# Gated attention block with three head types, output projection and layer norm

A Trainium2 kernel in Tile, and a series of changes to it. Each change is traced through the code, then its result is given.

Input `x` is transposed through the identity into `xh` and `xl`, a rounded part and its remainder, and most products are three matmuls over such pairs. Sixteen projection groups of eight weight chunks run on the tensor engine into the four `pj` PSUM banks, with `load_chunk` fetching and splitting chunks two ahead. Each chunk spans four units of a clock, and `at_unit` hangs the attention steps of the sixteen heads (stick-breaking, differential, forgetting) on those units, so they are issued between projection products. The gated head outputs take over the `h` and `l` slots of `kx`, and four output groups with a residual and `layer_norm` finish. `keep_in_program_order` fixes the tensor engine's order, and slot releases and tracked dependencies order everything else.

## The inputs

The reference program's inputs, by name, type and shape:

~~~text
x: float32 [1, 512, 2048]
w_in: float32 [1, 2048, 8198]
b_f: float32 [1, 6]
diff_lambda: float32 [1, 4, 64]
diff_subln_g: float32 [1, 128]
w_out: float32 [1, 2048, 2048]
ln_g: float32 [1, 2048]
ln_b: float32 [1, 2048]
~~~

## The kernel

This version passes the check below.

~~~python
import math
from contextlib import ExitStack
import concourse.bass as bass
import concourse.tile as tile
from concourse import mybir
from concourse._compat import with_exitstack
from concourse.masks import make_identity
F32 = mybir.dt.float32
F32R = mybir.dt.float32r
AF = mybir.ActivationFunctionType
ALU = mybir.AluOpType
AX = mybir.AxisListType
P = 128
S = 512
D = 2048
NT = S // P
NK = D // P
KC = 2
HD = 128
NF, NS, ND = 6, 6, 4
FW, SW, DW = NF * HD, NS * HD, ND * HD
O_FQ, O_FK, O_FV, O_FG = 0, FW, 2 * FW, 3 * FW
O_SQ = 4 * FW
O_SK, O_SV, O_SG = O_SQ + SW, O_SQ + 2 * SW, O_SQ + 3 * SW
O_DQ = O_SQ + 4 * SW
O_DK, O_DV, O_DG = O_DQ + DW, O_DQ + 2 * DW, O_DQ + 3 * DW
O_FF = O_DQ + 4 * DW
BIG = 1.0e30
ALPHA = 2.0 ** 0.25
LAM_INIT = 0.8 - 0.6 * math.exp(-0.3 * 0)
LN_EPS = 1e-5
SUB_EPS = 1e-5
PSUM = bass.MemoryType.PSUM
ORDER = list(range(NF, NF + NS + ND)) + list(range(NF))
def head_cols(h):
    if h < NF:
        base, w, j = 0, FW, h
    elif h < NF + NS:
        base, w, j = O_SQ, SW, h - NF
    else:
        base, w, j = O_DQ, DW, h - NF - NS
    return tuple(base + i * w + j * HD for i in range(4))
def runs(cols):
    out = []
    for i, c in enumerate(cols):
        if out and out[-1][1] + out[-1][2] == c:
            out[-1][2] += HD
        else:
            out.append([i * HD, c, HD])
    return out
UNITS = NK // KC * 4
AHEAD = 2
@with_exitstack
def trunk(ctx, tc, x, w_in, b_f, lam_p, subln_g, w_out, ln_g, ln_b, out):
    nc = tc.nc
    V, A, G, T = nc.vector, nc.scalar, nc.gpsimd, nc.tensor
    xf = x[0]
    w1 = w_in[0].rearrange("(kt p) c -> p kt c", p=P)
    w2 = w_out[0].rearrange("(kt p) c -> p kt c", p=P)
    of = out[0]
    const = ctx.enter_context(tc.tile_pool(name="const", bufs=1))
    wpool = ctx.enter_context(tc.tile_pool(name="wpool", bufs=2))
    kx = ctx.enter_context(tc.tile_pool(name="kx", bufs=1))
    dram = ctx.enter_context(tc.tile_pool(name="dram", bufs=1, space=bass.MemoryType.DRAM))
    ps_p = ctx.enter_context(tc.tile_pool(name="ps_p", bufs=1, space=PSUM))
    ps_a = ctx.enter_context(tc.tile_pool(name="ps_a", bufs=1, space=PSUM))
    def psL(name):
        return ps_a.tile([P, 512], F32, tag="L", bufs=2, name=name)
    def psT(name):
        return ps_a.tile([P, 512], F32, tag="T", bufs=1, name=name)
    def psO(name):
        return ps_a.tile([P, 512], F32, tag="O", bufs=1, name=name)
    def mm(ps, lhs, rhs, start, stop):
        tc.keep_in_program_order(T.matmul(ps, lhs, rhs, start=start, stop=stop))
    def transpose(dst, src, idt):
        tc.keep_in_program_order(T.transpose(dst, src, idt))
    def mm3(ps, ah, al, bh, bl, first, last):
        mm(ps, ah, bh, first, False)
        mm(ps, ah, bl, False, False)
        mm(ps, al, bh, False, last)
    def split(hi, lo, src, scale=None):
        if scale is None:
            A.copy(hi, src)
            V.tensor_tensor(out=lo, in0=src, in1=hi.bitcast(F32), op=ALU.subtract)
        else:
            A.activation(hi, src, AF.Copy, scale=scale)
            V.scalar_tensor_tensor(out=lo, in0=src, scalar=scale, in1=hi.bitcast(F32),
                                   op0=ALU.mult, op1=ALU.subtract)
    A.preload_act_table_set("natural_log_exp_and_others")
    groups = []
    for quad in range(4):
        hq = ORDER[4 * quad:4 * quad + 4]
        for kind in ("qk", "v", "qk", "g"):
            if kind == "qk":
                hs = hq[:2] if len(groups) % 4 == 0 else hq[2:]
                cols = [head_cols(h)[0] for h in hs] + [head_cols(h)[1] for h in hs]
            else:
                hs = hq
                cols = [head_cols(h)[2 if kind == "v" else 3] for h in hs]
            groups.append((kind, hs, cols))
    NG = len(groups)
    NJ = NK // KC
    chunks = [(w1, g, j) for g in range(NG) for j in range(NJ)]
    chunks += [(w2, g, j) for g in range(NG, NG + 4) for j in range(NJ)]
    ready = {}
    RES = (NG + 3) * NJ + NJ // 2
    def load_chunk(n):
        w, g, j = chunks[n]
        raw = wpool.tile([P, KC, 512], F32, tag="raw", bufs=4, name=f"raw{n}")
        if w is w1:
            for dst, src, wd in runs(groups[g][2]):
                nc.sync.dma_start(raw[:, :, dst:dst + wd], w[:, j * KC:(j + 1) * KC, src:src + wd])
        else:
            k0, c0 = ORDER[j * KC], (g - NG) * 512
            nc.sync.dma_start(raw, w[:, k0:k0 + KC, c0:c0 + 512])
        if n < RES:
            hi = wpool.tile([P, KC, 512], F32R, tag="whi", bufs=3, name=f"whi{n}")
            lo = wpool.tile([P, KC, 512], F32R, tag="wlo", bufs=3, name=f"wlo{n}")
        else:
            hi = fin.tile([P, KC, 512], F32R, name=f"whi{n}")
            lo = fin.tile([P, KC, 512], F32R, name=f"wlo{n}")
        split(hi, lo, raw)
        ready[n] = (hi, lo)
    events = {}
    clock = [0]
    def at_unit(u, fn):
        events.setdefault(u, []).append(fn)
    def tick():
        for fn in events.pop(clock[0], ()):
            fn()
        clock[0] += 1
    def run_group(g, acc, product, evac, after_chunk=None):
        for j in range(NJ):
            n = g * NJ + j
            for c in range(4):
                if c == 0 and n + AHEAD < len(chunks) and n + AHEAD not in ready:
                    load_chunk(n + AHEAD)
                tick()
                for k in range(KC):
                    product(ready[n], k, j * KC + k, c)
                if j == NJ - 1:
                    evac(c, acc[c])
            del ready[n]
            if after_chunk is not None:
                after_chunk(j)
    ident = const.tile([P, P], F32, name="ident")
    make_identity(nc, ident)
    ones32 = const.tile([P, P], F32, name="ones32")
    V.memset(ones32, 1.0)
    onesr = const.tile([P, P], F32R, name="onesr")
    V.tensor_copy(onesr, ones32)
    xh = [kx.tile([P, S], F32R, tag=f"h{kt}", name=f"xh{kt}") for kt in range(NK)]
    xl = [kx.tile([P, S], F32R, tag=f"l{kt}", name=f"xl{kt}") for kt in range(NK)]
    mh, ml = {}, {}
    mixd = dram.tile([NK, P, S], F32, name="mixd")
    cd = dram.tile([NF, S], F32, name="cd")
    with ExitStack() as actx:
        at = actx.enter_context(tc.tile_pool(name="at", bufs=1))
        def wk(name):
            return at.tile([P, S], F32, tag="wk", bufs=8, name=name)
        def st(name):
            return at.tile([P, 1], F32, tag="st", bufs=24, name=name)
        xv = xf.rearrange("(tb p) c -> p tb c", p=P)
        xraw = []
        def load_x(c):
            xr = at.tile([P, NT, 512], F32, tag=("pth", "ptl")[c % 2], name=f"xr{c}")
            c0 = 0
            for wd in (128, 128, 256) if c == 0 else (256, 256):
                nc.scalar.dma_start(xr[:, :, c0:c0 + wd], xv[:, :, c * 512 + c0:c * 512 + c0 + wd])
                c0 += wd
            xraw.append(xr)
        def transpose_x(kt):
            c, s = divmod(kt, 4)
            pt = (psL, psL, psT, psO)[s](f"xt{kt}")
            for tb in range(NT):
                transpose(pt[:, tb * P:(tb + 1) * P], xraw[c][:, tb, s * P:(s + 1) * P], ident)
            split(xh[kt], xl[kt], pt)
        rel = const.tile([P, S], F32, name="rel")
        cmask = const.tile([P, S], F32, name="cmask")
        lam = const.tile([P, 1], F32, name="lam")
        g8 = const.tile([P, 1], F32, name="g8")
        def constants():
            G.iota(rel, pattern=[[-1, S]], base=S - P, channel_multiplier=1,
                   allow_small_or_imprecise_dtypes=True)
            V.memset(cmask, 0.0)
            G.affine_select(out=cmask[:, S - P:], in_=cmask[:, S - P:], pattern=[[-1, P]], base=0,
                            channel_multiplier=1, compare_op=ALU.is_ge, fill=BIG)
            lp = const.tile([P, 4, 64], F32, name="lp")
            nc.gpsimd.dma_start(lp, lam_p[0].rearrange("a b -> (a b)").partition_broadcast(P))
            lpp = const.tile([P, 2, 64], F32, name="lpp")
            V.tensor_mul(lpp, lp[:, 0::2, :], lp[:, 1::2, :])
            ls = const.tile([P, 2], F32, name="ls")
            V.tensor_reduce(out=ls, in_=lpp, op=ALU.add, axis=AX.X)
            le = const.tile([P, 2], F32, name="le")
            A.activation(le, ls, AF.Exp)
            V.tensor_sub(lam, le[:, 0:1], le[:, 1:2])
            V.tensor_scalar_add(lam, lam, LAM_INIT)
            nc.gpsimd.dma_start(g8, subln_g.rearrange("a d -> d a"))
            V.tensor_scalar_mul(g8, g8, 1.0 - LAM_INIT)
        ncq = const.tile([P, NT, NF], F32, name="ncq")
        ff = {}
        def ff_start():
            wf = at.tile([P, NK, NF], F32, name="wf")
            nc.gpsimd.dma_start(wf, w1[:, :, O_FF:O_FF + NF])
            bfc = at.tile([NF, 1], F32, name="bfc")
            nc.gpsimd.dma_start(bfc, b_f.rearrange("a h -> h a"))
            wfs = at.tile([P, NK, 32 + NF], F32R, tag="pth", bufs=1, name="wfs")
            wz = at.tile([P, NK // 2, 32 + NF], F32, tag="wk", bufs=8, name="wz")
            V.memset(wz, 0.0)
            for i in range(2):
                V.tensor_copy(wfs[:, i * NK // 2:(i + 1) * NK // 2], wz)
            split(wfs[:, :, :NF], wfs[:, :, 32:], wf)
            ff.update(w=wfs, b=bfc)
        def ff_products(k0):
            wfs = ff["w"]
            if k0 == 0:
                ff["ps"] = psO("ffps")
            ps = ff["ps"]
            for kt in range(k0, k0 + 4):
                if kt == 0:
                    mm(ps[:32 + NF], wfs[:, kt, :], xh[kt], True, False)
                mm(ps[:NF], wfs[:, kt, :NF], xl[kt], False, False)
                if kt > 0:
                    mm(ps[:32 + NF], wfs[:, kt, :], xh[kt], False, kt == NK - 1)
            if k0 + 4 < NK:
                return
            u = wk("ffu")[:NF]
            A.activation(u, ps[:NF], AF.Identity, bias=ff["b"])
            V.tensor_tensor(out=u, in0=u, in1=ps[32:32 + NF], op=ALU.add)
            e = wk("ffe")[:NF]
            A.activation(e, u, AF.Abs)
            A.activation(e, e, AF.Exp, scale=-1.0)
            A.activation(e, e, AF.Ln, bias=1.0)
            V.scalar_tensor_tensor(out=e, in0=u, scalar=0.0, in1=e, op0=ALU.min, op1=ALU.subtract)
            c = at.tile([P, S], F32, tag="mx", bufs=4, name="ffc")[:NF]
            V.tensor_tensor_scan(out=c, data0=e, data1=e, initial=0.0, op0=ALU.add, op1=ALU.min)
            nc.sync.dma_start(cd, c)
            ff["c"] = c
        def ff_end():
            c = ff["c"]
            pc = psT("cqps")
            for i in range(NT):
                transpose(pc[:, i * NF:(i + 1) * NF], c[:, i * P:(i + 1) * P], ident[:NF, :NF])
            A.activation(ncq.rearrange("p i h -> p (i h)"), pc[:, :NT * NF], AF.Copy, scale=-1.0)
        qs, ks, vt, mixed = {}, {}, {}, {}
        def evac_qk(hs):
            h0 = hs[0]
            fox, sb = h0 < NF, NF <= h0 < NF + NS
            scale = HD ** -0.5 if sb else (-(HD ** -0.5) if fox else -((HD // 2) ** -0.5))
            def evac(c, ps):
                h = hs[c % 2]
                if not (fox or sb):
                    evac_diff(c, h, ps, scale)
                    return
                d, nm = (qs, "q") if c < 2 else (ks, "k")
                hi = at.tile([P, S], F32R, tag=f"{nm}h{c % 2}", name=f"{nm}h{h}")
                lo = at.tile([P, S], F32R, tag=f"{nm}l{c % 2}", name=f"{nm}l{h}")
                split(hi, lo, ps, scale if c < 2 else None)
                d[h] = (hi, lo)
            return evac
        def evac_diff(c, h, ps, scale):
            s = c % 2
            top, bot = slice(0, 64), slice(64, P)
            if c < 2:
                a = at.tile([P, S], F32R, tag=f"qh{s}", name=f"qa{h}")
                b = at.tile([P, S], F32R, tag=f"ql{s}", name=f"qb{h}")
                for tl, hr, lr in ((a, top, bot), (b, bot, top)):
                    A.activation(tl[hr], ps[hr], AF.Copy, scale=scale)
                    V.scalar_tensor_tensor(out=tl[lr], in0=ps[hr], scalar=scale,
                                           in1=tl[hr].bitcast(F32), op0=ALU.mult, op1=ALU.subtract)
                qs[h] = (a, b)
            else:
                a = at.tile([P, S], F32R, tag=f"kh{s}", name=f"ka{h}")
                b = at.tile([P, S], F32R, tag=f"kx{s}", name=f"kb{h}")
                lo = at.tile([P, S], F32R, tag=f"kl{s}", name=f"kl{h}")
                for tl, hr, lr in ((a, top, bot), (b, bot, top)):
                    A.copy(tl[hr], ps[hr])
                    V.tensor_tensor(out=lo[hr], in0=ps[hr], in1=tl[hr].bitcast(F32), op=ALU.subtract)
                    A.copy(tl[lr], ps[hr])
                ks[h] = (a, b, lo)
        def evac_v(q):
            def evac(t, ps):
                hi = at.tile([P, 512], F32R, tag=f"vh{t}", name=f"vh{q}_{t}")
                lo = at.tile([P, 512], F32R, tag=f"vl{t}", name=f"vl{q}_{t}")
                split(hi, lo, ps)
                vt[q, t] = (hi, lo)
            return evac
        def evac_g(hs):
            def evac(c, ps):
                h = hs[c]
                e = wk(f"ge{h}")
                A.activation(e, ps, AF.Exp, scale=-1.0)
                s = at.tile([P, S], F32, tag=f"g{c}", name=f"g{h}")
                A.copy(s, ps)
                V.tensor_scalar_add(e, e, 1.0)
                for i in range(NT):
                    V.reciprocal(e[:, i * P:(i + 1) * P], e[:, i * P:(i + 1) * P])
                G.tensor_tensor(out=s, in0=s, in1=e, op=ALU.mult)
                gt[h] = s
                if h in mixed:
                    gate(h)
            return evac
        gt = {}
        def gate(h):
            mx = mixed[h]
            kt = ORDER.index(h)
            if kt < NK - 4:
                G.tensor_tensor(out=mx, in0=mx, in1=gt[h], op=ALU.mult)
                nc.sync.dma_start(mixd[kt], mx)
            else:
                V.tensor_mul(mx, mx, gt[h])
                into_slot(kt, mx)
        def into_slot(kt, src):
            mh[kt] = kx.tile([P, S], F32R, tag=f"h{kt}", name=f"mh{kt}")
            ml[kt] = kx.tile([P, S], F32R, tag=f"l{kt}", name=f"ml{kt}")
            split(mh[kt], ml[kt], src)
        def load_mix(kt):
            mr = wpool.tile([P, S], F32, tag="mr", bufs=2, name=f"mr{kt}")
            nc.scalar.dma_start(mr, mixd[kt])
            into_slot(kt, mr)
        pt_of = {}
        def qk_block(ps, h, i):
            n = (i + 1) * P
            bs = slice(i * P, (i + 1) * P)
            (qh, ql), (kh, kl) = qs[h], ks[h]
            mm3(ps[:, :n], qh[:, bs], ql[:, bs], kh[:, :n], kl[:, :n], True, True)
        def qk_diff(ps, h, i, c):
            n = (i + 1) * P
            bs = slice(i * P, (i + 1) * P)
            rows = slice(64 * c, 64 * c + 64)
            q, k, kl = qs[h][c], ks[h][c], ks[h][2]
            mm(ps[:, :n], q[:, bs], k[:, :n], True, False)
            mm(ps[:, :n], q[rows, bs], kl[rows, :n], False, True)
        def softmax_exp(ps, dt_, i, nm):
            n = (i + 1) * P
            u = wk(f"u{nm}")
            m = st(f"m{nm}")
            V.tensor_tensor_reduce(out=u[:, :n], in0=ps[:, :n], in1=dt_, op0=ALU.add, op1=ALU.min,
                                   scale=1.0, scalar=3.0e38, accum_out=m)
            sm = st(f"s{nm}")
            A.activation(u[:, :n], u[:, :n], AF.Exp, bias=m, scale=-1.0, accum_out=sm)
            r = st(f"r{nm}")
            V.reciprocal(r, sm)
            return u, r
        def fox_weights(h, i, aux):
            n = (i + 1) * P
            nm = f"{h}_{i}"
            if i == 0:
                aux["cb"] = at.tile([P, S], F32, tag="cb", bufs=1, name=f"cb{h}")
                nc.gpsimd.dma_start(aux["cb"], cd[h].partition_broadcast(P))
            dt_ = wk(f"d{nm}")
            A.activation(dt_[:, :n], aux["cb"][:, :n], AF.Identity, bias=ncq[:, i, h:h + 1])
            G.affine_select(out=dt_[:, i * P:n], in_=dt_[:, i * P:n], pattern=[[-1, P]], base=0,
                            channel_multiplier=1, compare_op=ALU.is_ge, fill=BIG)
            ps = psL(f"l{nm}")
            qk_block(ps, h, i)
            p, r = softmax_exp(ps, dt_[:, :n], i, nm)
            V.tensor_scalar_mul(p[:, :n], p[:, :n], r)
            return p
        def sb_weights(h, i, aux):
            n = (i + 1) * P
            nm = f"{h}_{i}"
            ps = psL(f"l{nm}")
            qk_block(ps, h, i)
            z = ps[:, :n]
            e = wk(f"e{nm}")
            ev = e[:, :n]
            A.activation(ev, z, AF.Abs)
            A.activation(ev, ev, AF.Exp, scale=-1.0)
            A.activation(ev, ev, AF.Ln, bias=1.0)
            V.scalar_tensor_tensor(out=ev, in0=z, scalar=0.0, in1=ev, op0=ALU.max, op1=ALU.add)
            G.affine_select(out=e[:, i * P:n], in_=e[:, i * P:n], pattern=[[-1, P]], base=-1,
                            channel_multiplier=1, compare_op=ALU.is_ge, fill=0.0)
            rv = wk(f"rs{nm}")
            V.tensor_tensor_scan(out=rv[:, :n][:, ::-1], data0=ev[:, ::-1], data1=ev[:, ::-1],
                                 initial=0.0, op0=ALU.add, op1=ALU.max)
            V.tensor_tensor(out=rv[:, :n], in0=z, in1=rv[:, :n], op=ALU.subtract)
            G.affine_select(out=rv[:, i * P:n], in_=rv[:, i * P:n], pattern=[[-1, P]], base=-1,
                            channel_multiplier=1, compare_op=ALU.is_ge, fill=-BIG)
            A.activation(rv[:, :n], rv[:, :n], AF.Exp)
            return rv
        def diff_weights(h, i, aux):
            n = (i + 1) * P
            if i == 0:
                slope = 2.0 ** (-8.0 * (h - NF - NS + 1) / ND)
                aux["eb"] = at.tile([P, S], F32, tag="cb", bufs=1, name=f"eb{h}")
                V.scalar_tensor_tensor(out=aux["eb"], in0=rel, scalar=slope, in1=cmask,
                                       op0=ALU.mult, op1=ALU.add)
            pr = []
            for c in range(2):
                ps = psL(f"l{h}_{i}_{c}")
                qk_diff(ps, h, i, c)
                pr.append(softmax_exp(ps, aux["eb"][:, S - n:], i, f"{h}_{i}_{c}"))
            (p0, r0), (p1, r1) = pr
            V.tensor_mul(r1, r1, lam)
            V.tensor_scalar_mul(p1[:, :n], p1[:, :n], r1)
            V.scalar_tensor_tensor(out=p0[:, :n], in0=p0[:, :n], scalar=r0, in1=p1[:, :n],
                                   op0=ALU.mult, op1=ALU.subtract)
            return p0
        def transpose_w(h, i, w):
            if i == 0:
                pt_of[h] = (at.tile([P, NT, S], F32R, tag="pth", bufs=1, name=f"pth{h}"),
                            at.tile([P, NT, S], F32R, tag="ptl", bufs=1, name=f"ptl{h}"))
            pth, ptl = pt_of[h]
            pt = psT(f"pt{h}_{i}")
            for kb in range(i + 1):
                transpose(pt[:, kb * P:(kb + 1) * P], w[:, kb * P:(kb + 1) * P], ident)
            src = pt[:, :(i + 1) * P].rearrange("p (kb q) -> p kb q", q=P)
            split(pth[:, :i + 1, i * P:(i + 1) * P], ptl[:, :i + 1, i * P:(i + 1) * P], src)
        def weighted_v(h, aux):
            o = psO(f"o{h}")
            pth, ptl = pt_of[h]
            pos = ORDER.index(h)
            hc = slice((pos % 4) * P, (pos % 4 + 1) * P)
            for kb in range(NT):
                vh, vl = vt[pos // 4, kb]
                q = slice(kb * P, S)
                mm3(o[:, q], vh[:, hc], vl[:, hc], pth[:, kb, q], ptl[:, kb, q],
                    kb == 0, kb == NT - 1)
            mx = at.tile([P, S], F32, tag="mx", bufs=4, name=f"mx{h}")
            A.copy(mx, o)
            if not NF + NS <= h:
                mixed[h] = mx
                if h in gt:
                    gate(h)
                return
            sq = wk(f"sq{h}")
            A.activation(sq, o, AF.Square)
            sqh = at.tile([P, S], F32R, tag="sqh", name=f"sqh{h}")
            sql = at.tile([P, S], F32R, tag="sql", name=f"sql{h}")
            split(sqh, sql, sq)
            aux.update(mx=mx, sq=(sqh, sql))
        def sub_norm(h, aux):
            ss = psO(f"ss{h}")
            mm(ss, onesr, aux["sq"][0], True, False)
            mm(ss, onesr, aux["sq"][1], False, True)
            v = wk(f"v{h}")
            V.tensor_scalar(out=v, in0=ss, scalar1=1.0 / HD, scalar2=SUB_EPS, op0=ALU.mult, op1=ALU.add)
            y, t = wk(f"ry{h}"), wk(f"rt{h}")
            rsqrt(v, y, t)
            mx = aux["mx"]
            V.scalar_tensor_tensor(out=mx, in0=mx, scalar=g8, in1=y, op0=ALU.mult, op1=ALU.mult)
            mixed[h] = mx
            if h in gt:
                gate(h)
        def rsqrt(v, y, t):
            A.activation(y, v, AF.Ln)
            A.activation(y, y, AF.Exp, scale=-0.5)
            V.tensor_mul(t, y, y)
            V.scalar_tensor_tensor(out=t, in0=t, scalar=-0.5, in1=v, op0=ALU.mult, op1=ALU.mult)
            V.scalar_tensor_tensor(out=y, in0=t, scalar=1.5, in1=y, op0=ALU.add, op1=ALU.mult)
        def attend(h, u0, every, lag):
            weights = fox_weights if h < NF else sb_weights if h < NF + NS else diff_weights
            aux, ws = {}, {}
            def scores(i):
                ws[i] = weights(h, i, aux)
            for i in range(NT):
                at_unit(u0 + i * every, lambda i=i: scores(i))
                at_unit(u0 + i * every + lag, lambda i=i: transpose_w(h, i, ws.pop(i)))
            u = u0 + (NT - 1) * every + lag + 2
            at_unit(u, lambda: weighted_v(h, aux))
            if h >= NF + NS:
                at_unit(u + 5, lambda: sub_norm(h, aux))
        for n, h in enumerate(ORDER):
            w = n + 1
            if n < 14:
                attend(h, w * UNITS + (9 if n % 4 == 0 else 3), 6, 8)
            else:
                attend(h, 15 * UNITS + (3, 13)[n - 14], 3, 5)
        load_x(0)
        load_chunk(0)
        load_x(1)
        transpose_x(0)
        transpose_x(1)
        load_chunk(1)
        at_unit(5, lambda: load_x(2))
        at_unit(13, lambda: load_x(3))
        for kt in range(2, NK):
            at_unit(kt // 2 * 4 - 4 + 2 * (kt % 2), lambda kt=kt: transpose_x(kt))
        at_unit(5, constants)
        at_unit(24, ff_start)
        for k0 in range(0, NK, 4):
            at_unit(UNITS + 2 + k0 // 2, lambda k0=k0: ff_products(k0))
        at_unit(UNITS + 20, ff_end)
        for g, (kind, hs, cols) in enumerate(groups):
            acc = [ps_p.tile([P, 512], F32, tag=f"pj{c}", name=f"p{g}_{c}") for c in range(4)]
            def product_T(wp, k, kt, c, acc=acc):
                cs = slice(c * P, (c + 1) * P)
                mm3(acc[c], wp[0][:, k, cs], wp[1][:, k, cs], xh[kt], xl[kt], kt == 0, kt == NK - 1)
            def product_N(wp, k, kt, c, acc=acc):
                ts = slice(c * P, (c + 1) * P)
                mm3(acc[c], xh[kt][:, ts], xl[kt][:, ts], wp[0][:, k, :], wp[1][:, k, :],
                    kt == 0, kt == NK - 1)
            evac = {"qk": evac_qk, "g": evac_g}[kind](hs) if kind != "v" else evac_v(g // 4)
            late = None
            if g == NG - 1:
                def late(j):
                    for kt in range(j * KC, (j + 1) * KC):
                        if kt < NK - 4:
                            load_mix(kt)
            run_group(g, acc, product_N if kind == "v" else product_T, evac, late)
        for u in sorted(events):
            for fn in events.pop(u):
                fn()
    fin = ctx.enter_context(tc.tile_pool(name="fin", bufs=1))
    yt = []
    for t in range(NT):
        y = fin.tile([P, D], F32, name=f"y{t}")
        nc.scalar.dma_start(y, xf[t * P:(t + 1) * P, :])
        yt.append(y)
    gb = fin.tile([P, D], F32, name="gb")
    nc.gpsimd.dma_start(gb, ln_g[0].partition_broadcast(P))
    bb = fin.tile([P, D], F32, name="bb")
    nc.gpsimd.dma_start(bb, ln_b[0].partition_broadcast(P))
    stt = [fin.tile([P, 8, 6], F32, name=f"stt{t}") for t in range(NT)]
    def y_evac(t, c, ps):
        n = ps.shape[-1]
        ysl = yt[t][:, c * 256:c * 256 + n]
        V.scalar_tensor_tensor(out=ysl, in0=ysl, scalar=ALPHA, in1=ps, op0=ALU.mult, op1=ALU.add)
        for i in range(n // 256):
            V.bn_stats(out=stt[t][:, c + i, :], in_=ysl[:, i * 256:(i + 1) * 256])
    def layer_norm(t):
        y = yt[t]
        mv = fin.tile([P, 2], F32, name=f"mv{t}")
        V.bn_aggr(out=mv, in_=stt[t])
        v = fin.tile([P, 1], F32, name=f"lv{t}")
        V.tensor_scalar_add(v, mv[:, 1:2], LN_EPS)
        r = fin.tile([P, 1], F32, name=f"lr{t}")
        tt = fin.tile([P, 1], F32, name=f"lt{t}")
        A.activation(r, v, AF.Ln)
        A.activation(r, r, AF.Exp, scale=-0.5)
        V.tensor_mul(tt, r, r)
        V.scalar_tensor_tensor(out=tt, in0=tt, scalar=-0.5, in1=v, op0=ALU.mult, op1=ALU.mult)
        V.scalar_tensor_tensor(out=r, in0=tt, scalar=1.5, in1=r, op0=ALU.add, op1=ALU.mult)
        nm_ = fin.tile([P, 1], F32, name=f"ln{t}")
        V.scalar_tensor_tensor(out=nm_, in0=mv[:, 0:1], scalar=-1.0, in1=r, op0=ALU.mult, op1=ALU.mult)
        for cg in (3, 0, 1, 2):
            cs = slice(cg * 512, (cg + 1) * 512)
            if cg == 3:
                A.activation(y[:, cs], y[:, cs], AF.Identity, bias=nm_, scale=r)
                G.tensor_tensor(out=y[:, cs], in0=y[:, cs], in1=gb[:, cs], op=ALU.mult)
                G.tensor_tensor(out=y[:, cs], in0=y[:, cs], in1=bb[:, cs], op=ALU.add)
            else:
                V.scalar_tensor_tensor(out=y[:, cs], in0=y[:, cs], scalar=mv[:, 0:1], in1=gb[:, cs],
                                       op0=ALU.subtract, op1=ALU.mult)
                V.scalar_tensor_tensor(out=y[:, cs], in0=y[:, cs], scalar=r, in1=bb[:, cs],
                                       op0=ALU.mult, op1=ALU.add)
            nc.sync.dma_start(of[t * P:(t + 1) * P, cs], y[:, cs])
    def out_product(wp, k, kt, t, c0, ps):
        ts = slice(t * P, (t + 1) * P)
        cs = slice(c0, c0 + ps.shape[-1])
        mm3(ps, mh[kt][:, ts], ml[kt][:, ts], wp[0][:, k, cs], wp[1][:, k, cs], kt == 0, kt == NK - 1)
    for g in range(NG, NG + 3):
        acc = [ps_p.tile([P, 512], F32, tag=f"pj{t}", name=f"p{g}_{t}") for t in range(NT)]
        run_group(g, acc, lambda wp, k, kt, t: out_product(wp, k, kt, t, 0, acc[t]),
                  lambda t, ps: y_evac(t, 2 * (g - NG), ps))
    g = NG + 3
    acc = [[(0, ps_p.tile([P, 512], F32, tag=f"pj{t}", name=f"p{g}_{t}"))] for t in range(NT)]
    acc[-1] = [(0, acc[-1][0][1][:, :256]), (256, psT("p_end")[:, :256])]
    for j in range(NJ // 2):
        n = g * NJ + j
        for i in (n + AHEAD, NJ // 2 + n + j // 2 + 2):
            if i < len(chunks) and i not in ready:
                load_chunk(i)
        for t in range(NT):
            for c0, ps in acc[t]:
                for k in range(KC):
                    out_product(ready[n], k, j * KC + k, t, c0, ps)
    for n in range(RES, len(chunks)):
        if n not in ready:
            load_chunk(n)
    for t in range(NT):
        for c0, ps in acc[t]:
            for j in range(NJ // 2, NJ):
                for k in range(KC):
                    out_product(ready[g * NJ + j], k, j * KC + k, t, c0, ps)
            y_evac(t, 6 + c0 // 256, ps)
        layer_norm(t)
_INS = ["x", "w_in", "b_f", "diff_lambda", "diff_subln_g", "w_out", "ln_g", "ln_b"]
_OUTS = [((1, S, D), "float32")]
def kernel(**inputs):
    import numpy as _np
    import concourse.bacc as _bacc
    import concourse.tile as _tile
    from concourse import mybir as _mybir
    from concourse.bass_utils import run_bass_kernel_spmd as _run
    nc = _bacc.Bacc("TRN2", target_bir_lowering=False, num_devices=1)
    arrays, args = {}, []
    for name in _INS:
        a = _np.ascontiguousarray(inputs[name])
        arrays[f"in_{name}_dram"] = a
        args.append(nc.dram_tensor(f"in_{name}_dram", a.shape, _mybir.dt.from_np(a.dtype), kind="ExternalInput").ap())
    for i, (shape, dtype) in enumerate(_OUTS):
        dt = _mybir.dt.from_np(_np.dtype(dtype))
        args.append(nc.dram_tensor(f"out_{i}_dram", shape, dt, kind="ExternalOutput").ap())
    with _tile.TileContext(nc, schedule_with_timeline_sim=True) as tc:
        trunk(tc, *args)
    r = _run(nc, [arrays], core_ids=[0])
    return r.results[0]["out_0_dram"]
~~~

## The check

Each version is built for the chip and then run in the instruction-level simulator with its race detector on. The run must end, and the outputs must be finite and agree with the reference within bounds. A version can fail by a data race (a PSUM bank conflict among them), a semaphore race, a deadlock, NaN or inf, wrong values, a read of memory that it has not written, or a refusal by the build. The simulator fills memory that was never written with NaN and refuses most reads of bytes that still belong to an earlier tile. Tile gives a tile its slot at its first write; tiles of one tag take their slots in the order in which the code first writes them, while other ready work may be reordered; a deadlock over slots is found when the kernel is built.

## Change 1, to the kernel above

~~~diff
--- before.py
+++ after.py
@@ -49,6 +49,8 @@
             out.append([i * HD, c, HD])
     return out
 UNITS = NK // KC * 4
+WARM = 5
+NRES = 3
 AHEAD = 2
 @with_exitstack
 def trunk(ctx, tc, x, w_in, b_f, lam_p, subln_g, w_out, ln_g, ln_b, out):
@@ -103,7 +105,7 @@
     chunks = [(w1, g, j) for g in range(NG) for j in range(NJ)]
     chunks += [(w2, g, j) for g in range(NG, NG + 4) for j in range(NJ)]
     ready = {}
-    RES = (NG + 3) * NJ + NJ // 2
+    RES = (NG + 3) * NJ + NRES
     def load_chunk(n):
         w, g, j = chunks[n]
         raw = wpool.tile([P, KC, 512], F32, tag="raw", bufs=4, name=f"raw{n}")
@@ -132,7 +134,16 @@
     def run_group(g, acc, product, evac, after_chunk=None):
         for j in range(NJ):
             n = g * NJ + j
-            for c in range(4):
+            if n == 0:
+                load_chunk(AHEAD)
+                for k in range(KC):
+                    if k > 0:
+                        transpose_x(k)
+                    for c in range(4):
+                        if k == KC - 1:
+                            tick()
+                        product(ready[n], k, k, c)
+            for c in range(4) if n > 0 else ():
                 if c == 0 and n + AHEAD < len(chunks) and n + AHEAD not in ready:
                     load_chunk(n + AHEAD)
                 tick()
@@ -147,6 +158,9 @@
     make_identity(nc, ident)
     ones32 = const.tile([P, P], F32, name="ones32")
     V.memset(ones32, 1.0)
+    warm = psO("warm")
+    for _ in range(WARM):
+        mm(warm[:, :P], ones32, ones32, True, True)
     onesr = const.tile([P, P], F32R, name="onesr")
     V.tensor_copy(onesr, ones32)
     xh = [kx.tile([P, S], F32R, tag=f"h{kt}", name=f"xh{kt}") for kt in range(NK)]
@@ -164,11 +178,12 @@
         xraw = []
         def load_x(c):
             xr = at.tile([P, NT, 512], F32, tag=("pth", "ptl")[c % 2], name=f"xr{c}")
-            c0 = 0
-            for wd in (128, 128, 256) if c == 0 else (256, 256):
-                nc.scalar.dma_start(xr[:, :, c0:c0 + wd], xv[:, :, c * 512 + c0:c * 512 + c0 + wd])
-                c0 += wd
             xraw.append(xr)
+            if c > 0:
+                x_part(c, 0, 256)
+                x_part(c, 256, 512)
+        def x_part(c, c0, c1):
+            nc.sync.dma_start(xraw[c][:, :, c0:c1], xv[:, :, c * 512 + c0:c * 512 + c1])
         def transpose_x(kt):
             c, s = divmod(kt, 4)
             pt = (psL, psL, psT, psO)[s](f"xt{kt}")
@@ -464,19 +479,29 @@
         for n, h in enumerate(ORDER):
             w = n + 1
             if n < 14:
-                attend(h, w * UNITS + (9 if n % 4 == 0 else 3), 6, 8)
+                attend(h, w * UNITS + (13 if n % 4 == 0 else 3), 6, 8)
             else:
                 attend(h, 15 * UNITS + (3, 13)[n - 14], 3, 5)
         load_x(0)
-        load_chunk(0)
+        x_part(0, 0, 128)
+        first = wpool.tile([P, KC, 512], F32, tag="raw", bufs=4, name="raw0")
+        hi = wpool.tile([P, KC, 512], F32R, tag="whi", bufs=3, name="whi0")
+        lo = wpool.tile([P, KC, 512], F32R, tag="wlo", bufs=3, name="wlo0")
+        ready[0] = (hi, lo)
+        for k in range(KC):
+            for dst, src, wd in runs(groups[0][2]):
+                nc.sync.dma_start(first[:, k, dst:dst + wd], w1[:, k, src:src + wd])
+            if k == 0:
+                x_part(0, 128, 256)
+                transpose_x(0)
+            split(hi[:, k], lo[:, k], first[:, k])
+        x_part(0, 256, 512)
+        load_chunk(1)
         load_x(1)
-        transpose_x(0)
-        transpose_x(1)
-        load_chunk(1)
         at_unit(5, lambda: load_x(2))
         at_unit(13, lambda: load_x(3))
         for kt in range(2, NK):
-            at_unit(kt // 2 * 4 - 4 + 2 * (kt % 2), lambda kt=kt: transpose_x(kt))
+            at_unit(kt // 2 * 4 - 2 + kt % 2, lambda kt=kt: transpose_x(kt))
         at_unit(5, constants)
         at_unit(24, ff_start)
         for k0 in range(0, NK, 4):
@@ -557,9 +582,9 @@
     g = NG + 3
     acc = [[(0, ps_p.tile([P, 512], F32, tag=f"pj{t}", name=f"p{g}_{t}"))] for t in range(NT)]
     acc[-1] = [(0, acc[-1][0][1][:, :256]), (256, psT("p_end")[:, :256])]
-    for j in range(NJ // 2):
+    for j in range(NRES):
         n = g * NJ + j
-        for i in (n + AHEAD, NJ // 2 + n + j // 2 + 2):
+        for i in (n + AHEAD, n + AHEAD + j + 1):
             if i < len(chunks) and i not in ready:
                 load_chunk(i)
         for t in range(NT):
@@ -571,7 +596,7 @@
             load_chunk(n)
     for t in range(NT):
         for c0, ps in acc[t]:
-            for j in range(NJ // 2, NJ):
+            for j in range(NRES, NJ):
                 for k in range(KC):
                     out_product(ready[g * NJ + j], k, j * KC + k, t, c0, ps)
             y_evac(t, 6 + c0 // 256, ps)
~~~

The start now runs warm-up matmuls, loads `x` and chunk 0 in pieces on `nc.sync`, interleaves chunk 0's products with `transpose_x`, moves some event units, and keeps five final chunks in `fin`. Two things are to be checked: whether every `transpose_x(kt)` is issued before the products reading `xh[kt]` and before its `pth` or `ptl` slot is retaken, and whether the larger `fin` fits in SBUF.

`load_x(0)` only makes `xr0`; `x_part` fills columns 0 to 255 before `transpose_x(0)` and the rest right after the start loop. Chunk 0 runs its `k = 0` products after `transpose_x(0)` and its `k = 1` products after `transpose_x(1)`, ticking units 0 to 3. The other blocks come at `kt // 2 * 4 - 2 + kt % 2`: blocks 2j and 2j+1 at units 4j-2 and 4j-1, while chunk j's products begin at unit 4j. In `pth`, `xr0` is last read at unit 3 and `xr2` loads at 5; `xr2` is last read at 19 and `wfs` comes at 24. In `ptl`, `xr1` is last read at 11 and `xr3` loads at 13. A head at offset 13 runs `weighted_v` at offset 41, before the next head's first `transpose_w` at 43 retakes both slots. The `warm` matmuls precede `transpose_x(3)`, the next user of `O`. Every order holds.

`fin` opens after `at` closes. `RES` is 155, so five chunks take 40,960 B per partition, four `y` tiles 32,768, `gb` and `bb` 16,384, and the statistics 1,408: 91,520 B. `const`, `wpool` and `kx` hold 7,392 + 45,056 + 65,536 B of 208 KiB, leaving about 95,008 B, so `fin` fits.

Verdict: it passes the check.

Result: the version passed the check.

## Change 2, to the kernel above

~~~diff
--- before.py
+++ after.py
@@ -171,6 +171,8 @@
             xraw.append(xr)
         def transpose_x(kt):
             c, s = divmod(kt, 4)
+            if s == 0:
+                load_x(c)
             pt = (psL, psL, psT, psO)[s](f"xt{kt}")
             for tb in range(NT):
                 transpose(pt[:, tb * P:(tb + 1) * P], xraw[c][:, tb, s * P:(s + 1) * P], ident)
@@ -473,8 +475,6 @@
         transpose_x(0)
         transpose_x(1)
         load_chunk(1)
-        at_unit(5, lambda: load_x(2))
-        at_unit(13, lambda: load_x(3))
         for kt in range(2, NK):
             at_unit(kt // 2 * 4 - 4 + 2 * (kt % 2), lambda kt=kt: transpose_x(kt))
         at_unit(5, constants)
~~~

`transpose_x` now calls `load_x(c)` at the first block of each column group, and the two events that loaded groups 2 and 3 are removed. Two things are to be checked: whether `xraw[c]` is the tile holding column group `c` at every transpose, and whether each `load_x` can take its `pth` or `ptl` slot without waiting on work queued behind it.

The start still calls `load_x(0)` and `load_x(1)`, and `load_x` ends in `xraw.append(xr)`. `transpose_x(0)` then has `s == 0` and calls `load_x(0)` again, so `xraw[2]` is a second copy of column group 0. `transpose_x(4)`, at unit 4, calls `load_x(1)`, so `xraw[3]` is a second copy of group 1. `transpose_x(8)` appends group 2 at index 4 but reads `xraw[2]`; `transpose_x(12)` appends group 3 at index 5 but reads `xraw[3]`. Hence `xh[8]` to `xh[11]` hold columns 0 to 511 of `x`, and `xh[12]` to `xh[15]` hold columns 512 to 1023.

As to the slots, the second `xr0` waits for blocks 0 to 3, which read the first one; the second `xr1` waits for blocks 4 to 7. Those blocks need only PSUM banks that their splits free, and the splits, being ready work, may be reordered ahead of a waiting load, so no circle closes and the program runs.

Every projection multiplies rows 1024 to 2047 of `w_in` by the wrong half of `x`. Queries, keys, values, gates and forget terms are all wrong numbers.

Verdict: it gives wrong values.

Result: the version gave wrong values.

~~~text
output 0 (1, 512, 2048): relative error 1.280e+00 (under 2e-2 is asked for); farthest at (0, 449, 81): -31.233291625976562 for 19.463876724243164
~~~

## Change 3, to the kernel above

~~~diff
--- before.py
+++ after.py
@@ -171,6 +171,8 @@
             xraw.append(xr)
         def transpose_x(kt):
             c, s = divmod(kt, 4)
+            if s == 0:
+                load_x(c)
             pt = (psL, psL, psT, psO)[s](f"xt{kt}")
             for tb in range(NT):
                 transpose(pt[:, tb * P:(tb + 1) * P], xraw[c][:, tb, s * P:(s + 1) * P], ident)
@@ -469,7 +471,7 @@
                 attend(h, 15 * UNITS + (3, 13)[n - 14], 3, 5)
         load_x(0)
         load_chunk(0)
-        load_x(1)
+        load_x_done = []
         transpose_x(0)
         transpose_x(1)
         load_chunk(1)
~~~

`transpose_x` now calls `load_x(c)` at the first block of each column group, and the early `load_x(1)` gives way to an unused list. Two things are to be checked: whether the order of appends leaves column group `c` at `xraw[c]` for every transpose, and whether each write to the `pth` and `ptl` slots comes after the last read of the tile it replaces.

`load_x` appends its tile to `xraw`, and `transpose_x` indexes that list by `c`. The start appends group 0 at index 0, and `transpose_x(0)`, with `s == 0`, appends group 0 again at index 1. At unit 4 `transpose_x(4)` appends group 1 at index 2, and at unit 5 the event appends group 2 at index 3. Blocks 4 to 7 therefore read `xraw[1]`, group 0; blocks 8 to 11 read `xraw[2]`, group 1; blocks 12 to 15 read `xraw[3]`, group 2. Group 3 is appended at indices 5 and 6, which no block reads.

In `pth` the second `xr0` waits for block 3, `xr2` waits for block 7, and the second `xr2` waits for block 15, ahead of `wfs`. In `ptl` `xr3` waits for block 11. Each write follows the last read of the tile it replaces, and no waiting load feeds a block that must come first, so the slots neither race nor lock.

The data is still displaced: `xh[4]` to `xh[15]` hold the columns of the group before theirs, and all projections sum mismatched rows and columns.

Verdict: it gives wrong values.

Result: the version gave wrong values.

~~~text
output 0 (1, 512, 2048): relative error 1.344e+00 (under 2e-2 is asked for); farthest at (0, 275, 1134): -31.31244468688965 for 18.224445343017578
~~~

## Change 4, to the kernel above

~~~diff
--- before.py
+++ after.py
@@ -204,7 +204,7 @@
             nc.gpsimd.dma_start(wf, w1[:, :, O_FF:O_FF + NF])
             bfc = at.tile([NF, 1], F32, name="bfc")
             nc.gpsimd.dma_start(bfc, b_f.rearrange("a h -> h a"))
-            wfs = at.tile([P, NK, 32 + NF], F32R, tag="pth", bufs=1, name="wfs")
+            wfs = at.tile([P, NK, 32 + NF], F32R, name="wfs")
             wz = at.tile([P, NK // 2, 32 + NF], F32, tag="wk", bufs=8, name="wz")
             V.memset(wz, 0.0)
             for i in range(2):
~~~

The tile `wfs` in `ff_start` leaves the shared `pth` tag and gets a tag and slot of its own in the `at` pool. Two things are to be checked: whether `at`, with this added slot, still fits in SBUF beside `const`, `wpool` and `kx`, and whether the remaining `pth` tiles, `xr0`, `xr2` and the `pth{h}` tiles, still follow one another with each released before the next first write.

The pool `at` is open together with `const`, `wpool` and `kx`. Per partition `const` takes 7,392 B, `wpool` 45,056 B (four `raw`, three `whi`, three `wlo`, two `mr`) and `kx` 32 × 2,048 = 65,536 B. The Trainium skill's page "SBUF — State Buffer" gives about 208 KiB usable, 212,992 B, so at most 95,008 B remain for `at`.

`at` already holds `wk` 16,384, `st` 768, `pth` and `ptl` 16,384, ten query and key slots 20,480, eight value slots 16,384, `g0` to `g3` 8,192, `mx` 8,192, `sqh` and `sql` 4,096, `cb` 2,048, `wf` 384 and `bfc` 32: 93,344 B. Under `pth`, `wfs` cost nothing, since its 16 × 38 × 4 = 2,432 B lay inside an 8,192 B slot. With its own tag the pool needs 95,776 B.

The `pth` sequence itself is orderly: `xr0` is last read at unit 2 before `xr2` at 5, and `xr2` at 18 before the first head's tile at 49. The pool, however, is 768 B or more too large to be placed.

Verdict: the build refuses it.

Result: the version was refused by the build.

~~~text
ValueError: Not enough space for pool "at" with 93.53125 kb per partition, max_allocated=0 in MemoryType.SB. There was 92.625 kb per partition left
  Pool allocated at kernel.py:158
  line 597, in kernel: trunk(tc, *args)
~~~

## Change 5, on top of change 1

~~~diff
--- before.py
+++ after.py
@@ -49,7 +49,7 @@
             out.append([i * HD, c, HD])
     return out
 UNITS = NK // KC * 4
-WARM = 5
+WARM = 10
 NRES = 3
 AHEAD = 2
 @with_exitstack
@@ -134,16 +134,7 @@
     def run_group(g, acc, product, evac, after_chunk=None):
         for j in range(NJ):
             n = g * NJ + j
-            if n == 0:
-                load_chunk(AHEAD)
-                for k in range(KC):
-                    if k > 0:
-                        transpose_x(k)
-                    for c in range(4):
-                        if k == KC - 1:
-                            tick()
-                        product(ready[n], k, k, c)
-            for c in range(4) if n > 0 else ():
+            for c in range(4):
                 if c == 0 and n + AHEAD < len(chunks) and n + AHEAD not in ready:
                     load_chunk(n + AHEAD)
                 tick()
@@ -491,10 +482,10 @@
         for k in range(KC):
             for dst, src, wd in runs(groups[0][2]):
                 nc.sync.dma_start(first[:, k, dst:dst + wd], w1[:, k, src:src + wd])
+            split(hi[:, k], lo[:, k], first[:, k])
+            transpose_x(k)
             if k == 0:
                 x_part(0, 128, 256)
-                transpose_x(0)
-            split(hi[:, k], lo[:, k], first[:, k])
         x_part(0, 256, 512)
         load_chunk(1)
         load_x(1)
@@ -557,19 +548,15 @@
         V.tensor_mul(tt, r, r)
         V.scalar_tensor_tensor(out=tt, in0=tt, scalar=-0.5, in1=v, op0=ALU.mult, op1=ALU.mult)
         V.scalar_tensor_tensor(out=r, in0=tt, scalar=1.5, in1=r, op0=ALU.add, op1=ALU.mult)
-        nm_ = fin.tile([P, 1], F32, name=f"ln{t}")
-        V.scalar_tensor_tensor(out=nm_, in0=mv[:, 0:1], scalar=-1.0, in1=r, op0=ALU.mult, op1=ALU.mult)
-        for cg in (3, 0, 1, 2):
-            cs = slice(cg * 512, (cg + 1) * 512)
-            if cg == 3:
-                A.activation(y[:, cs], y[:, cs], AF.Identity, bias=nm_, scale=r)
-                G.tensor_tensor(out=y[:, cs], in0=y[:, cs], in1=gb[:, cs], op=ALU.mult)
-                G.tensor_tensor(out=y[:, cs], in0=y[:, cs], in1=bb[:, cs], op=ALU.add)
-            else:
-                V.scalar_tensor_tensor(out=y[:, cs], in0=y[:, cs], scalar=mv[:, 0:1], in1=gb[:, cs],
-                                       op0=ALU.subtract, op1=ALU.mult)
-                V.scalar_tensor_tensor(out=y[:, cs], in0=y[:, cs], scalar=r, in1=bb[:, cs],
-                                       op0=ALU.mult, op1=ALU.add)
+        cut = (0, 512, 1024, 1280, 1792, D)
+        eng = (V, V, V, G, G)
+        pieces = [(e, slice(c0, c1)) for e, c0, c1 in zip(eng, cut, cut[1:])]
+        for e, cs in pieces:
+            e.scalar_tensor_tensor(out=y[:, cs], in0=y[:, cs], scalar=mv[:, 0:1], in1=gb[:, cs],
+                                   op0=ALU.subtract, op1=ALU.mult)
+        for e, cs in pieces:
+            e.scalar_tensor_tensor(out=y[:, cs], in0=y[:, cs], scalar=r, in1=bb[:, cs],
+                                   op0=ALU.mult, op1=ALU.add)
             nc.sync.dma_start(of[t * P:(t + 1) * P, cs], y[:, cs])
     def out_product(wp, k, kt, t, c0, ps):
         ts = slice(t * P, (t + 1) * P)
~~~

Warm-up matmuls double, chunk 0 returns to the common loop with its splits ahead of its transposes, and `layer_norm` applies two fused operations to five column pieces shared between `V` and `G`. Two things are to be checked: whether `G.scalar_tensor_tensor` is accepted on GpSimd with the per-partition scalars `mv` and `r`, and whether `xh` and `xl` are written before the products that read them.

`eng = (V, V, V, G, G)` pairs columns 1280 to 1791 and 1792 to 2047 with `G`, and both loops call `e.scalar_tensor_tensor` on each piece. In the version it starts from, every `scalar_tensor_tensor` is on `V`, and `G` gets `iota`, `affine_select`, `tensor_tensor` and DMAs. A `scalar_tensor_tensor` with a per-partition scalar such as `mv[:, 0:1]` is an instruction of the Vector engine alone; GpSimd has no such form. When `layer_norm(0)` reaches its fourth piece, the first loop asks `G` for that instruction, and the build has nothing legal to emit.

The other place is in order. `x_part(0, 0, 128)` precedes `transpose_x(0)`, `x_part(0, 128, 256)` precedes `transpose_x(1)`, and both transposes are issued before `run_group` starts. Blocks 2j and 2j+1 follow at units 4j-2 and 4j-1, ahead of chunk j at unit 4j, so `xh` and `xl` are written before their products. The program is stopped while it is being traced, at the first operation that `G` is handed in `layer_norm`.

Verdict: the build refuses it.

Result: the version was refused by the build.

~~~text
ValueError: I-7720: Engine Pool is invalid for TensorScalarPtr instruction. Must be DVE. A scalar_tensor_tensor runs only on the Vector engine (DVE), and the compiler refuses the program. Use nc.vector.scalar_tensor_tensor
  line 609, in kernel: trunk(tc, *args)
  line 590, in trunk: layer_norm(t)
  line 555, in layer_norm: e.scalar_tensor_tensor(out=y[:, cs], in0=y[:, cs], scalar=mv[:, 0:1], in1=gb[:, cs],
~~~

## Change 6, on top of change 1

~~~diff
--- before.py
+++ after.py
@@ -557,17 +557,15 @@
         V.tensor_mul(tt, r, r)
         V.scalar_tensor_tensor(out=tt, in0=tt, scalar=-0.5, in1=v, op0=ALU.mult, op1=ALU.mult)
         V.scalar_tensor_tensor(out=r, in0=tt, scalar=1.5, in1=r, op0=ALU.add, op1=ALU.mult)
-        nm_ = fin.tile([P, 1], F32, name=f"ln{t}")
-        V.scalar_tensor_tensor(out=nm_, in0=mv[:, 0:1], scalar=-1.0, in1=r, op0=ALU.mult, op1=ALU.mult)
-        for cg in (3, 0, 1, 2):
-            cs = slice(cg * 512, (cg + 1) * 512)
-            if cg == 3:
-                A.activation(y[:, cs], y[:, cs], AF.Identity, bias=nm_, scale=r)
-                G.tensor_tensor(out=y[:, cs], in0=y[:, cs], in1=gb[:, cs], op=ALU.mult)
+        cols = [slice(c * 512, (c + 1) * 512) for c in (3, 0, 1, 2)]
+        for cs in cols:
+            V.scalar_tensor_tensor(out=y[:, cs], in0=y[:, cs], scalar=mv[:, 0:1], in1=gb[:, cs],
+                                   op0=ALU.subtract, op1=ALU.mult)
+        for i, cs in enumerate(cols):
+            if i == 0:
+                A.activation(y[:, cs], y[:, cs], AF.Copy, scale=r)
                 G.tensor_tensor(out=y[:, cs], in0=y[:, cs], in1=bb[:, cs], op=ALU.add)
             else:
-                V.scalar_tensor_tensor(out=y[:, cs], in0=y[:, cs], scalar=mv[:, 0:1], in1=gb[:, cs],
-                                       op0=ALU.subtract, op1=ALU.mult)
                 V.scalar_tensor_tensor(out=y[:, cs], in0=y[:, cs], scalar=r, in1=bb[:, cs],
                                        op0=ALU.mult, op1=ALU.add)
             nc.sync.dma_start(of[t * P:(t + 1) * P, cs], y[:, cs])
~~~

`layer_norm` now runs the subtract-and-multiply by `gb` on `V` for all four column slices first, then scales one slice on `A` and adds `bb` on `G`. Two things are to be checked: whether `AF.Copy` with the tile `r` as `scale` multiplies each partition by its own value, and whether every slice of `y` receives both steps in order before its `dma_start`.

`r` is a `[P, 1]` tile, the inverse root of `v` taken on `A` and refined on `V`. The call `A.activation(y[:, cs], y[:, cs], AF.Copy, scale=r)` passes it as the scale. The Trainium skill's page "ScalarE: Activation LUTs" states that scale may be a per-partition pointer operand, applied to each input before the function; Copy then returns the product. Each partition, which is one row of the sequence, is thus multiplied by its own `r`.

`cols` lists columns 1536 to 2047, then the other three slices, covering 0 to 2047 once. The first loop sets every slice to `(y - mean) * gb` on `V`. In the second loop slice 0 of the list is scaled on `A` and gets `bb` on `G`; the other three get `y * r + bb` on `V`. The `dma_start` stands inside that loop, after the last write of its slice. All steps work in place on `y`, so tracked dependencies order `V`, `A`, `G` and the store. The value is `(y - mean) * gb * r + bb`, and the dropped `nm_` has no other reader.

Verdict: it passes the check.

Result: the version passed the check.

## Change 7, to the kernel above

~~~diff
--- before.py
+++ after.py
@@ -232,7 +232,7 @@
             A.activation(e, e, AF.Exp, scale=-1.0)
             A.activation(e, e, AF.Ln, bias=1.0)
             V.scalar_tensor_tensor(out=e, in0=u, scalar=0.0, in1=e, op0=ALU.min, op1=ALU.subtract)
-            c = at.tile([P, S], F32, tag="mx", bufs=4, name="ffc")[:NF]
+            c = at.tile([P, S], F32, name="ffc")[:NF]
             V.tensor_tensor_scan(out=c, data0=e, data1=e, initial=0.0, op0=ALU.add, op1=ALU.min)
             nc.sync.dma_start(cd, c)
             ff["c"] = c
~~~

The tile `ffc` in `ff_products` leaves the four-buffer `mx` tag and gets a slot of its own in the `at` pool. Two things are to be checked: whether the `at` pool with this extra slot fits in SBUF beside the other open pools, and whether `ffc` keeps its contents until the store to `cd` and the transposes in `ff_end` have read them.

`ffc` is requested as `[P, S]` in F32 and only then sliced with `[:NF]`, so its slot takes 2,048 B on every partition. Under `mx` it borrowed one of four slots that the heads use; with its own tag it adds a slot while `mx` keeps all four. The other slots of `at` are `wk` 16,384, `st` 768, `pth` and `ptl` 16,384, ten for queries and keys 20,480, eight for values 16,384, `g0` to `g3` 8,192, `mx` 8,192, `sqh` and `sql` 4,096, `cb` 2,048, `wf` 384 and `bfc` 32. That is 93,344 B, and 95,392 B with `ffc`.

Beside it `const` holds 7,392 B, `wpool` 45,056 B and `kx` 65,536 B. Of the 224 KiB per partition 16 KiB are DMA scratch, so at most 212,992 - 117,984 = 95,008 B are left.

The contents would be safe: the scan writes `c` at unit 40, the store to `cd` and the four transposes of `ff_end` at unit 52 read it, and nothing else uses that slot. The pool is nevertheless at least 384 B too large.

Verdict: the build refuses it.

Result: the version was refused by the build.

~~~text
ValueError: Not enough space for pool "at" with 93.15625 kb per partition, max_allocated=0 in MemoryType.SB. There was 92.625 kb per partition left
  Pool allocated at kernel.py:158
  line 597, in kernel: trunk(tc, *args)
~~~

## Change 8, on top of change 6

~~~diff
--- before.py
+++ after.py
@@ -49,7 +49,7 @@
             out.append([i * HD, c, HD])
     return out
 UNITS = NK // KC * 4
-WARM = 5
+WARM = 10
 NRES = 3
 AHEAD = 2
 @with_exitstack
@@ -134,16 +134,7 @@
     def run_group(g, acc, product, evac, after_chunk=None):
         for j in range(NJ):
             n = g * NJ + j
-            if n == 0:
-                load_chunk(AHEAD)
-                for k in range(KC):
-                    if k > 0:
-                        transpose_x(k)
-                    for c in range(4):
-                        if k == KC - 1:
-                            tick()
-                        product(ready[n], k, k, c)
-            for c in range(4) if n > 0 else ():
+            for c in range(4):
                 if c == 0 and n + AHEAD < len(chunks) and n + AHEAD not in ready:
                     load_chunk(n + AHEAD)
                 tick()
@@ -491,10 +482,10 @@
         for k in range(KC):
             for dst, src, wd in runs(groups[0][2]):
                 nc.sync.dma_start(first[:, k, dst:dst + wd], w1[:, k, src:src + wd])
+            split(hi[:, k], lo[:, k], first[:, k])
+            transpose_x(k)
             if k == 0:
                 x_part(0, 128, 256)
-                transpose_x(0)
-            split(hi[:, k], lo[:, k], first[:, k])
         x_part(0, 256, 512)
         load_chunk(1)
         load_x(1)
~~~

Warm-up matmuls double, chunk 0 goes through the common loop of `run_group`, and each half of chunk 0 is split before its `transpose_x`. Two things are to be checked: whether `transpose_x(1)` and the event-driven transposes read `xraw` columns already loaded and fill `xh` and `xl` before their products, and whether the `warm` tile gives up the `O` slot before `transpose_x(3)` needs it.

`x_part(0, 0, 128)` precedes the start loop. Its pass `k = 0` splits the first half of chunk 0, issues `transpose_x(0)` on columns 0 to 127, then loads columns 128 to 255; pass `k = 1` issues `transpose_x(1)` on those. `x_part(0, 256, 512)` follows, ahead of blocks 2 and 3 at units 2 and 3. Both start transposes, with their splits into `xh` and `xl`, are issued before `run_group`, whose chunk 0 reads only blocks 0 and 1. Blocks 2j and 2j+1 run at units 4j-2 and 4j-1, chunk j at 4j. Groups 1, 2 and 3 are loaded before unit 0, at 5 and at 13, and are first read at 6, 14 and 22.

`warm` holds the single `O` slot. Ten matmuls write it, each with start and stop set, and nothing reads it. All ten come before the first transpose in the tensor engine's kept order, so the slot is released long before `transpose_x(3)` asks for it at unit 3. Blocks 0, 1 and 2 use `L`, `L` and `T`.

Verdict: it passes the check.

Result: the version passed the check.

## Change 9, on top of change 6

~~~diff
--- before.py
+++ after.py
@@ -49,7 +49,6 @@
             out.append([i * HD, c, HD])
     return out
 UNITS = NK // KC * 4
-WARM = 5
 NRES = 3
 AHEAD = 2
 @with_exitstack
@@ -76,10 +75,13 @@
         tc.keep_in_program_order(T.matmul(ps, lhs, rhs, start=start, stop=stop))
     def transpose(dst, src, idt):
         tc.keep_in_program_order(T.transpose(dst, src, idt))
-    def mm3(ps, ah, al, bh, bl, first, last):
-        mm(ps, ah, bh, first, False)
-        mm(ps, ah, bl, False, False)
-        mm(ps, al, bh, False, last)
+    def mm3(ps, ah, al, bh, bl, first, last, part=None):
+        if part in (None, 0):
+            mm(ps, ah, bh, first, False)
+        if part in (None, 1):
+            mm(ps, ah, bl, False, False)
+        if part in (None, 2):
+            mm(ps, al, bh, False, last)
     def split(hi, lo, src, scale=None):
         if scale is None:
             A.copy(hi, src)
@@ -123,6 +125,8 @@
             lo = fin.tile([P, KC, 512], F32R, name=f"wlo{n}")
         split(hi, lo, raw)
         ready[n] = (hi, lo)
+    def load_late(dst, src):
+        tc.keep_in_program_order(nc.sync.dma_start(dst, src))
     events = {}
     clock = [0]
     def at_unit(u, fn):
@@ -139,10 +143,11 @@
                 for k in range(KC):
                     if k > 0:
                         transpose_x(k)
-                    for c in range(4):
-                        if k == KC - 1:
-                            tick()
-                        product(ready[n], k, k, c)
+                    for part in range(3):
+                        for c in range(4):
+                            if k == KC - 1 and part == 2:
+                                tick()
+                            product(ready[n], k, k, c, part)
             for c in range(4) if n > 0 else ():
                 if c == 0 and n + AHEAD < len(chunks) and n + AHEAD not in ready:
                     load_chunk(n + AHEAD)
@@ -159,8 +164,10 @@
     ones32 = const.tile([P, P], F32, name="ones32")
     V.memset(ones32, 1.0)
     warm = psO("warm")
-    for _ in range(WARM):
-        mm(warm[:, :P], ones32, ones32, True, True)
+    def warm_up(n):
+        for _ in range(n):
+            mm(warm[:, :P], ones32, ones32, True, True)
+    warm_up(5)
     onesr = const.tile([P, P], F32R, name="onesr")
     V.tensor_copy(onesr, ones32)
     xh = [kx.tile([P, S], F32R, tag=f"h{kt}", name=f"xh{kt}") for kt in range(NK)]
@@ -201,7 +208,7 @@
             G.affine_select(out=cmask[:, S - P:], in_=cmask[:, S - P:], pattern=[[-1, P]], base=0,
                             channel_multiplier=1, compare_op=ALU.is_ge, fill=BIG)
             lp = const.tile([P, 4, 64], F32, name="lp")
-            nc.gpsimd.dma_start(lp, lam_p[0].rearrange("a b -> (a b)").partition_broadcast(P))
+            load_late(lp, lam_p[0].rearrange("a b -> (a b)").partition_broadcast(P))
             lpp = const.tile([P, 2, 64], F32, name="lpp")
             V.tensor_mul(lpp, lp[:, 0::2, :], lp[:, 1::2, :])
             ls = const.tile([P, 2], F32, name="ls")
@@ -210,7 +217,7 @@
             A.activation(le, ls, AF.Exp)
             V.tensor_sub(lam, le[:, 0:1], le[:, 1:2])
             V.tensor_scalar_add(lam, lam, LAM_INIT)
-            nc.gpsimd.dma_start(g8, subln_g.rearrange("a d -> d a"))
+            load_late(g8, subln_g.rearrange("a d -> d a"))
             V.tensor_scalar_mul(g8, g8, 1.0 - LAM_INIT)
         ncq = const.tile([P, NT, NF], F32, name="ncq")
         ff = {}
@@ -479,7 +486,7 @@
         for n, h in enumerate(ORDER):
             w = n + 1
             if n < 14:
-                attend(h, w * UNITS + (13 if n % 4 == 0 else 3), 6, 8)
+                attend(h, w * UNITS + (9 if n % 4 == 0 else 3), 6, 8)
             else:
                 attend(h, 15 * UNITS + (3, 13)[n - 14], 3, 5)
         load_x(0)
@@ -494,6 +501,7 @@
             if k == 0:
                 x_part(0, 128, 256)
                 transpose_x(0)
+                warm_up(3)
             split(hi[:, k], lo[:, k], first[:, k])
         x_part(0, 256, 512)
         load_chunk(1)
@@ -502,16 +510,17 @@
         at_unit(13, lambda: load_x(3))
         for kt in range(2, NK):
             at_unit(kt // 2 * 4 - 2 + kt % 2, lambda kt=kt: transpose_x(kt))
-        at_unit(5, constants)
+        at_unit(40, constants)
         at_unit(24, ff_start)
         for k0 in range(0, NK, 4):
             at_unit(UNITS + 2 + k0 // 2, lambda k0=k0: ff_products(k0))
         at_unit(UNITS + 20, ff_end)
         for g, (kind, hs, cols) in enumerate(groups):
             acc = [ps_p.tile([P, 512], F32, tag=f"pj{c}", name=f"p{g}_{c}") for c in range(4)]
-            def product_T(wp, k, kt, c, acc=acc):
+            def product_T(wp, k, kt, c, part=None, acc=acc):
                 cs = slice(c * P, (c + 1) * P)
-                mm3(acc[c], wp[0][:, k, cs], wp[1][:, k, cs], xh[kt], xl[kt], kt == 0, kt == NK - 1)
+                mm3(acc[c], wp[0][:, k, cs], wp[1][:, k, cs], xh[kt], xl[kt], kt == 0, kt == NK - 1,
+                    part)
             def product_N(wp, k, kt, c, acc=acc):
                 ts = slice(c * P, (c + 1) * P)
                 mm3(acc[c], xh[kt][:, ts], xl[kt][:, ts], wp[0][:, k, :], wp[1][:, k, :],
~~~

Chunk 0's products are issued part by part across the four accumulators, three more warm-up matmuls are added, and `constants` moves to unit 40 with its loads on `nc.sync` in program order. Two things are to be checked: whether each `pj` bank sees its `start` matmul before any other part, and whether `lam`, `g8`, `rel` and `cmask` are written before `diff_weights` and `sub_norm` read them.

Group 0 is of kind `qk`, so its `product` is `product_T`, which hands `part` to `mm3`. For `k = 0` the loop issues part 0 for `c` 0 to 3, each `mm(ps, ah, bh, first, False)` with `first` true because `kt == 0`; parts 1 and 2 follow over the same four banks. For `k = 1` all parts have `first` false. Each `pj` bank has one tile and sees its start matmul first, and the kept program order preserves that. The four ticks fall in part 2 of `k = 1`, so units 0 to 3 still pass and blocks 2 and 3 precede chunk 1. The extra warm-ups write only `warm`, before `transpose_x(3)` takes `O`. The heads that start a quad go back to offset 9: their queries and keys come from the group before, and their `weighted_v` at offset 37 follows the value group's evacuation at offsets 28 to 31.

`constants` runs at unit 40. Differential heads start at position 6 of `ORDER`, with `u0` = 7 × 32 + 3 = 227. There `diff_weights` first reads `rel`, `cmask` and `lam`; `sub_norm` reads `g8` at 227 + 28 + 5 = 260. The loads of `lp` and `g8` go to `const` slots of their own, which no earlier tile holds. All writes are therefore issued before their readers, and tracked dependencies make those readers wait.

Verdict: it passes the check.

Result: the version passed the check.
